# A change to a kernel

A Trainium2 kernel in raw Bass. Each change is traced through the code before it is run; then its result is given, and at the end why.

## The inputs

From the reference program:

~~~python
D_MODEL = 1024
BATCH = 1
SEQ = 512
DEPTH = 1
DEC_BATCH = 1
DEC_SEQ = 1024
PAST_LEN = 128
RMS_EPS = 1e-6
ATT_HEADS = 4
ATT_QK_DIM = 64
ATT_V_DIM = 2 * ATT_QK_DIM
ATT_WIDTH = ATT_HEADS * ATT_V_DIM
ROPE_DIM = ATT_QK_DIM // 4
ROPE_THETA = 500000.0
Q_BLOCK = 128
SSM_HEADS = 8
SSM_HEAD_DIM = 64
SSM_WIDTH = SSM_HEADS * SSM_HEAD_DIM
SSM_GROUPS = 2
SSM_STATE = 128
CONV_WIDTH = 5
CHUNK = 128
DT_MIN = 0.001
DT_MAX = 0.1
MIX_WIDTH = ATT_WIDTH + SSM_WIDTH
Q_COLS = ATT_HEADS * 2 * ATT_QK_DIM
K_COLS = ATT_HEADS * 2 * ATT_QK_DIM
V_COLS = ATT_WIDTH
Z_COLS = SSM_WIDTH
XBC_COLS = SSM_WIDTH + 2 * SSM_GROUPS * SSM_STATE
DT_COLS = 2 * SSM_HEADS
IN_COLS = Q_COLS + K_COLS + V_COLS + Z_COLS + XBC_COLS + DT_COLS
IN_SPLITS = (Q_COLS, Q_COLS + K_COLS, Q_COLS + K_COLS + V_COLS,
             Q_COLS + K_COLS + V_COLS + Z_COLS,
             Q_COLS + K_COLS + V_COLS + Z_COLS + XBC_COLS)
N_EXPERTS = 16
EXPERT_FF = 1024
CAPACITY_FACTOR = 2
~~~

The reference program's inputs, by name, type and shape:

~~~text
x_prompt: float32 [1, 512, 1024]
x_sample: float32 [1, 1024, 1024]
norm1_g: float32 [1, 1024]
w_in: float32 [1, 1024, 3088]
lam_qk: float32 [1, 4, 64]
attn_sub_g: float32 [1, 128]
conv_w: float32 [1, 5, 1024]
conv_b: float32 [1, 1024]
dt_bias: float32 [1, 2, 8]
a_log: float32 [1, 2, 8]
d_skip: float32 [1, 8]
ssm_norm_g: float32 [1, 512]
w_out: float32 [1, 1024, 1024]
norm2_g: float32 [1, 1024]
w_router: float32 [1, 1024, 16]
w_gate: float32 [1, 16, 1024, 1024]
w_up: float32 [1, 16, 1024, 1024]
w_down: float32 [1, 16, 1024, 1024]
final_g: float32 [1024]
~~~

## The kernel

This version passes the check below. Parts that the changes do not touch are left out, as marked.

~~~python
from contextlib import ExitStack
import concourse.bass as bass
from concourse import mybir
ALU = mybir.AluOpType
ACT = mybir.ActivationFunctionType
AX = mybir.AxisListType
F32 = mybir.dt.float32
F32R = mybir.dt.float32r
BF16 = mybir.dt.bfloat16
U32 = mybir.dt.uint32
P = 128
D = 1024
KT = D // P
CW = 256
BLK = 512
TPB = BLK // P
EPS = 1e-6
# ... lines 18 to 20 left out
NE = 16
# ... lines 22 to 24 left out
SEQS = [(0, 8, (0, 1), 128), (8, 4, (2,), 64)]
NT = 12
CONV_AT = (2, 4, 7, 9, 12, 14, 17, 19)
FIRST_CHUNK = {0: 0, 1: 13, 2: 30}
FIRST_OUT_CHUNK = (26, 43)
MOE_CHUNK = 47
ECH = 12
TILES = 20
TOK = 192
# ... lines 34 to 42 left out
class Order:
    def __init__(self, engine, sem):
        self.engine, self.sem, self.n = engine, sem, 0
    def step(self, ins):
        self.n += 1
        ins.then_inc(self.sem, 1)
    def wait(self):
        self.engine.wait_ge(self.sem, self.n)
    def link(self, ins):
        self.step(ins)
        self.wait()
def hybrid_encoder(nc, x, w_in, w_out, w_moe, params, consts, rope, gains, y):
# ... lines 55 to 57 left out
    def at(name, kb, shape, dt=F32):
        return nc.alloc_sbuf_tensor_at(name, shape, dt, offset=base + int(kb * KB) // 32 * 32)
    def sem(name):
        return ctx.enter_context(nc.semaphore(name))
    with ctx:
# ... lines 63 to 101 left out
        sq = [[at(f"sq{s}{i}", 16 + 16 * i + 8 * (1 - FIRST_OUT_CHUNK[s] % 2), [P, 4, BLK]) for i in range(2)]
# ... lines 103 to 105 left out
        mix_hi = at("mix_hi", 48, [P, KT, 1024], F32R)
        mix_lo = at("mix_lo", 96, [P, KT, 1024], F32R)
        x2 = at("x2", 128, [P, 8, D])
        h2 = at("h2", S0, [P, 4, D])
        h2T = at("h2T", 84, [P, 2, KT, P])
# ... lines 111 to 117 stand in the diff
        xT = at("xT", 56, [P, KT, 2 * TOK], F32R)
        hid = at("hid", 68, [P, KT, 2 * TOK], F32R)
        gr = at("gr", 80, [P, 2, TOK])
        ur = at("ur", 82, [P, 2, TOK])
        sg = at("sg", 84, [P, 2, TOK])
        hm = at("hm", 86, [P, 2, TOK])
        ye_s = at("ye_s", 88, [P, D])
        ye_p = at("ye_p", 92, [64, D])
        tp = at("tp", 96, [64, 2, 2 * CW])
        whi_x = at("whi_x", 128, [P, 2, KT, CW], F32R)
        wlo_x = at("wlo_x", 144, [P, 2, KT, CW], F32R)
        wraw_x = at("wraw_x", S0, [P, 2, KT * CW])
# ... lines 130 to 139 left out
        junk = at("junk", 188.5, [P, D], BF16)
# ... lines 141 to 144 left out
        small = at("small", o, [P, 8, NT])
# ... lines 146 to 152 left out
        topv = at("topv", o + 0.9, [NE, TOK])
        topi = at("topi", o + 1.65, [NE, TOK], U32)
        topf = at("topf", o + 2.4, [NE, TOK])
        o += 0.75
        gate_s = at("gate_s", o + 2.4, [P, NE])
        gate_p = at("gate_p", o + 2.5, [64, NE])
        idx_s = at("idx_s", o + 2.6, [P, NE], U32)
        idx_p = at("idx_p", o + 2.7, [64, NE], U32)
        gcur_s = at("gcur_s", o + 2.8, [P, 1])
        gcur_p = at("gcur_p", o + 2.85, [64, 1])
        gi_s = at("gi_s", o + 2.9, [P, 1], U32)
        gi_p = at("gi_p", o + 2.95, [64, 1], U32)
        si_s = at("si_s", o + 3.0, [P, 1], U32)
        si_p = at("si_p", o + 3.05, [64, 1], U32)
        pmark2 = at("pmark2", o + 3.3, [1, 8])
        fi_s = at("fi_s", o + 3.4, [P, 1], U32)
        fi_p = at("fi_p", o + 3.45, [64, 1], U32)
        pmark = at("pmark", o + 3.2, [1, 8])
# ... lines 171 to 176 left out
        psum = ctx.enter_context(nc.psum_tensor("psum", [P, 8 * 512], F32))
        pb = [psum[:, i * 512:(i + 1) * 512] for i in range(8)]
        z_dram = nc.dram_tensor("z_scratch", (3, P, 4, BLK), F32).ap()
        h2_dram = nc.dram_tensor("h2_scratch", (NT * P, D), F32).ap()
# ... lines 181 to 184 left out
        def p_(name, i=None, n=None):
            a, b = PAR[name]
            return par[:, a:b] if i is None else par[:, a + i:a + i + (n or 1)]
        ident = c("ident")
# ... lines 189 to 199 left out
        col_done, col_out, turn_done, rot_out = sem("col_done"), sem("col_out"), sem("turn_done"), sem("rot_out")
        z_out = [sem("z_out0"), sem("z_out1")]
        conv_done, conv_act = sem("conv_done"), sem("conv_act")
        phase_act, phase_dve, phase_pool = sem("phase_act"), sem("phase_dve"), sem("phase_pool")
# ... lines 204 to 223 left out
        att_done, part_out, x0_in = sem("att_done"), sem("part_out"), sem("x0_in")
        x2_in = [sem(f"x2_in{i}") for i in range(4)]
        op_done = sem("op_done")
        ms2_done = sem("ms2_done")
        ss2_done, rms2_done, h2_done, h2_turned, h2T_out = (sem("ss2_done"), sem("rms2_done"), sem("h2_done"),
                                                            sem("h2_turned"), sem("h2T_out"))
        x2_out = [sem(f"x2_out{i}") for i in range(4)]
        h2_out = [sem(f"h2_out{i}") for i in range(4)]
        lg_done = sem("lg_done")
        rt_v, rt_a, rt_p = sem("rt_v"), sem("rt_a"), sem("rt_p")
        own_dve, own_act, own_pool = sem("own_dve"), sem("own_act"), sem("own_pool")
# ... lines 235 to 240 stand in the diff
        sc_s, sc_p = sem("sc_s"), sem("sc_p")
        y_in = [sem(f"y_in{i}") for i in range(4)]
        fss, fms, frms, fy, y_out = sem("fss"), sem("fms"), sem("frms"), sem("fy"), sem("y_out")
        fix_in, fixed, fix_out = sem("fix_in"), sem("fixed"), sem("fix_out")
        end_in, end_s, end_p, end_done, end_out = (sem("end_in"), sem("end_s"), sem("end_p"), sem("end_done"),
                                                   sem("end_out"))
        half_added, adds_done, scattered = sem("half_added"), sem("adds_done"), sem("scattered")
# ... lines 248 to 250 left out
        def chunk_used(eng, g):
            if g < 0:
                return
            for s in (1, 0):
                if g >= FIRST_OUT_CHUNK[s] and (s == 1 or g < FIRST_CHUNK[2]):
                    nt = SEQS[s][1]
                    done = 4 * SEQS[0][1] if s else 0
                    eng.wait_ge(op_done, done + nt * (g - FIRST_OUT_CHUNK[s] + 1))
                    return
            b = max(b for b in range(3) if g >= FIRST_CHUNK[b])
            eng.wait_ge(col_done, NM * b + min(2 * (g - FIRST_CHUNK[b] + 1), NM))
        def turn_bank(t, q):
            return pb[(6, 4)[t % 2] + q]
        def down_banks(half):
# ... lines 265 to 270 stand in the diff
            return pb[(2, 3, 6, 7)[n % 4]]
        LATE = NE - 2
        def final_tile(t):
            if t < 11:
                return fin[:, t % 7, :]
            return moe_raw[0][:, 0:D]
# ... lines 277 to 280 left out
        def chunk_split(eng, e, j):
            eng.wait_ge(w_lo_done, e * ECH + MOE_CHUNK + j + 1)
# ... lines 283 to 308 left out
        def phase(eng, n, but=None):
            for s in (phase_act, phase_dve, phase_pool):
                if s is not but:
                    eng.wait_ge(s, n)
        @block.sync
        def _(sp):
# ... lines 315 to 342 left out
            def load_moe(e, j):
                sp.wait_ge(w_lo_done, e * ECH + (MOE_CHUNK + j + 1))
# ... lines 345 to 359 left out
            for j in range(ECH):
                load_moe(LATE, j)
                if j == 5:
                    sp.wait_ge(scattered, LATE + 1)
# ... lines 364 to 383 left out
        def _(pool):
# ... lines 385 to 392 left out
            for s, (t0, nt, blocks, cap) in enumerate(SEQS):
                ph = 7 * s
                L = nt * P
# ... lines 396 to 433 left out
                def q_lo(a, pieces):
                    h, i = (4 * a) // nt, (4 * a) % nt
                    for c_, half in pieces:
                        pool.wait_ge(qhi_done, 4 * (t0 + a) + Q_PIECES.index((c_, half)) + 1)
                        rows = slice(64 * c_, 64 * c_ + 64)
                        pool.tensor_tensor(qhl[64 * half:64 * half + 64, a % 2, 2 + c_, :],
                                           qT[rows, h, i * P:i * P + BLK],
                                           qhl[rows, a % 2, c_, :].bitcast(F32), ALU.subtract).then_inc(qlo_done, 1)
# ... lines 442 to 450 left out
                for cc in range(nt):
# ... lines 452 to 455 left out
                    for d in range(2):
                        ins = pool.tensor_tensor(
# ... lines 458 to 490 left out
                for k in (1, 3):
                    pool.wait_ge(mix_hi_done, KT * s + k + 1)
# ... lines 493 to 504 left out
                for j in range(nt):
                    t = t0 + j
                    pool.wait_ge(h2_done, t + 1)
                    if t >= 4:
                        pool.wait_ge(x2_out[t % 4], 16 * (t // 4))
                    pool.dma_start(acc_dram[t * P:(t + 1) * P, :], x2[:, j, :]).then_inc(x2_out[t % 4], 16)
                    pool.dma_start(h2_dram[t * P:(t + 1) * P, :], h2[:, t % 4, :]).then_inc(h2_out[t % 4], 16)
                for i in range(4):
# ... lines 513 to 531 stand in the diff
            def expert(e):
                pool.wait_ge(xturn, (e + 1) * 4)
                gather(e + 1)
# ... lines 535 to 541 stand in the diff
                pool.tensor_tensor(pmark[:, 0:1], pmark[:, 1:2], pmark[:, 2:3], ALU.add).then_inc(adds_done, 1)
                pool.indirect_dma_start(out=acc_dram, in_=ye_s[:, :], in_offset=None, compute_op=ALU.add,
                                        out_offset=bass.IndirectOffsetOnAxis(ap=si_s[:, 0:1], axis=0)
                                        ).then_inc(sc_s, 16)
                pool.indirect_dma_start(out=acc_dram, in_=ye_p[:, :], in_offset=None, compute_op=ALU.add,
                                        out_offset=bass.IndirectOffsetOnAxis(ap=si_p[:, 0:1], axis=0)
                                        ).then_inc(sc_p, 16)
                pool.wait_ge(sc_s, e * 16 + 16)
# ... lines 550 to 559 stand in the diff
                expert(e)
            expert(LATE)
            def rows_at(ap):
                return bass.IndirectOffsetOnAxis(ap=ap[:, 0:1], axis=0)
            pool.indirect_dma_start(out=fix_s[:, :], out_offset=None, in_=acc_dram, in_offset=rows_at(si_s)
                                    ).then_inc(fix_in, 16)
            pool.indirect_dma_start(out=fix_p[:, :], out_offset=None, in_=acc_dram, in_offset=rows_at(si_p)
                                    ).then_inc(fix_in, 16)
            pool.wait_ge(xturn, 4 * NE)
            pool.indirect_dma_start(out=xe_s[:, :], out_offset=None, in_=acc_dram, in_offset=rows_at(gi_s)
# ... lines 570 to 588 left out
        def _(act):
# ... lines 590 to 592 left out
            def split(g):
                act.wait_ge(raw_in[g % 2], 16 * (g // 2 + 1))
                chunk_used(act, g - 2)
                act.activation(whi[:, g % 2, :, :], wraw[:, g % 2, :].rearrange("p (k n) -> p k n", k=KT), ACT.Copy
                               ).then_inc(w_hi_done, 1)
            def rms(t):
# ... lines 599 to 602 left out
                act.activation(small[:, 2, t:t + 1], small[:, 1, t:t + 1], ACT.Sqrt).then_inc(rms_done, 1)
# ... lines 604 to 610 left out
            def end():
# ... lines 612 to 614 left out
                act.activation(mark[0:1, 4:5], mark[0:1, 5:6], ACT.Copy).then_inc(phase_act, 1)
            def use_table(function):
                tables.append(function)
                act.activation(mark2[0:1, len(tables):len(tables) + 1], mark2[0:1, 0:1], function)
            def squares(act, s, a):
# ... lines 620 to 624 left out
                act.activation(osq[:, :].rearrange("p (t n) -> p t n", t=4), oatt[:, i:i + 4, h * P:(h + 1) * P],
                               ACT.Square).then_inc(o_squared, 1)
# ... lines 627 to 630 left out
            act.activation(lamt[:, 2:4], lamt[:, 0:2], ACT.Exp).then_inc(own_act, 1)
            act.activation(stat[:, 0, :], p_("a_log"), ACT.Exp).then_inc(own_act, 1)
# ... lines 633 to 636 left out
            for s, (t0, nt, blocks, cap) in enumerate(SEQS):
                ph = 7 * s
                L = nt * P
# ... lines 640 to 699 left out
                for u in range(4 * nt + 2):
                    U = 4 * t0 + u
                    if u < 4 * nt:
                        sl = prob[s][u % 2]
                        for c_ in range(2):
# ... lines 705 to 707 left out
                            act.activation(sl[:, c_, 0:L], psum[:, 1024 * c_:1024 * c_ + L], ACT.Exp,
                                           bias=ostat[:, 0, 2 * (u % 2) + c_:2 * (u % 2) + c_ + 1],
                                           accum_out=ostat[:, 1, 2 * (u % 2) + c_:2 * (u % 2) + c_ + 1]
                                           ).then_inc(exp_done, 1)
                    if u >= 2:
                        w = u - 2
                        W = 4 * t0 + w
# ... lines 715 to 718 left out
                    if u == 2:
                        act.wait_ge(dt_v, 4 * s + 1)
                        act.activation(dts[:, 2, 0:16 * nt], dts[:, 1, 0:16 * nt], ACT.Exp).then_inc(dt_a, 1)
# ... lines 722 to 733 left out
                act.activation(asum[:, 2, 0:4 * nt], asum[:, 1, 0:4 * nt], ACT.Sqrt).then_inc(orms_done, 1)
                for i in range(nt):
                    act.wait_ge(ot_done, t0 + i + 1)
                    act.activation(qT[:, :, i * P:(i + 1) * P], pb[i % 2][:, :].rearrange("p (h n) -> p h n", h=4),
                                   ACT.Copy, scale=lamt[:, 8:9]).then_inc(ot_out, 1)
# ... lines 739 to 742 left out
                act.activation(dts[:, 8, 0:16 * nt], dts[:, 3, 0:16 * nt], ACT.Exp).then_inc(own_act, 1)
                act.activation(dts[:, 9, 0:16 * nt], dts[:, 4, 0:16 * nt], ACT.Exp).then_inc(dt_a, 1)
# ... lines 745 to 762 left out
                def row_exp(n4):
# ... lines 764 to 767 left out
                    act.activation(er[s][:, n % 4, :], row_bank(n), ACT.Exp).then_inc(e_done, 1)
# ... lines 769 to 791 left out
                for k in range(4):
                    act.activation(mix_hi[:, k, 0:L], qT[:, k, 0:L], ACT.Copy).then_inc(mix_hi_done, 1)
                phase(act, ph + 4, phase_act)
                for q in range(2 * nh):
                    g, hf = q // nh, q % nh
                    for i in range(2):
                        act.activation(sq[s][q // 2][:, 2 * (q % 2) + i, :], xbc[:, 2 * g + i, 2 + hf * BLK:2 + (hf + 1) * BLK],
                                       ACT.Square).then_inc(sq_done, 1)
                for k in range(4, KT):
                    act.activation(mix_hi[:, k, 0:L], xbc[:, k - 4, 2:2 + L], ACT.Copy, scale=p_("ssm_g", k - 4)
                                   ).then_inc(mix_hi_done, 1)
                end()
                phase(act, ph + 5, phase_act)
                act.wait_ge(nsum_done, s + 1)
                act.activation(sums[0:64 * nh, :], pb[6][0:64 * nh, :], ACT.Copy).then_inc(sums_out, 1)
                act.wait_ge(nms_done, s + 1)
                act.activation(dts[:, 1, 0:2 * nt], dts[:, 0, 0:2 * nt], ACT.Sqrt).then_inc(nrms_done, 1)
                for jo in range(4):
                    split(FIRST_OUT_CHUNK[s] + jo + 1)
# ... lines 811 to 830 stand in the diff
                                act.wait_ge(lg_done, t - 1)
# ... lines 832 to 845 stand in the diff
                for kk in pairs:
                    act.wait_ge(xturn, n * 4 + kk + 1)
                    act.activation(xT[:, 2 * kk:2 * kk + 2, 0:TOK], turned(kk), ACT.Copy).then_inc(xhi_done, 1)
            def final_square(n):
                if n < NT:
                    act.wait_ge(y_in[n % 4], 16 * (n // 4 + 1))
                    src, out = final_tile(n), small[:, 0, n:n + 1]
                elif n < 14:
                    act.wait_ge(fix_in, 32)
                    src, out = ((fix_s[:, :], small[:, 4, 0:1]), (fix_p[:, :], small[0:64, 4, 1:2]))[n - 12]
                else:
                    half, i = (0, 0, 1, 1)[n - 14], (0, 1, 1, 0)[n - 14]
                    cols = slice(half * BLK, (half + 1) * BLK)
# ... lines 859 to 863 left out
                act.activation(junk[0:src.shape[0], 0:src.shape[1]], src, ACT.Square, accum_out=out).then_inc(fss, 1)
            def roots(n, src, out):
                act.wait_ge(fms, n)
                act.activation(out, src, ACT.Sqrt).then_inc(frms, 1)
# ... lines 868 to 884 left out
            def expert(e, last, unrolled=True):
                act.activation(mark2[0:1, 15:16], mark2[0:1, 0:1], ACT.Silu)
                for j in range(ECH):
# ... lines 888 to 894 left out
                    if j < 8 and j % 2:
                        for ft in range(2):
                            act.wait_ge(red_done, e * 16 + 4 + 2 * (j - 1) + ft + 1)
                            act.wait_ge(hm_done, e * 8 + 2 + j - 1)
                            act.activation(sg[:, ft, :], gr[:, ft, :], ACT.Silu).then_inc(silu_done, 1)
                    if j in (2, 4, 6, 7):
                        f0 = j - 2 if j < 7 else 6
                        for ft in range(2):
                            act.wait_ge(hm_done, e * 8 + 2 + f0 + ft + 1)
                            act.activation(hid[:, f0 + ft, 0:TOK], hm[:, ft, :], ACT.Copy).then_inc(hhi_done, 1)
# ... lines 905 to 908 left out
                    if j in (9, 11) and last:
                        half = (j - 9) // 2
                        act.wait_ge(tile_done, e * TILES + 2 + 16 + (2 if half == 0 else 3))
                        act.activation(tp[:, half, :], down_banks(half)[1][64:P, :], ACT.Copy).then_inc(tp_done, 1)
# ... lines 913 to 916 left out
                        else:
                            final_square(16)
                            roots(5, small[0:64, 5, 5:6], small[0:64, 6, 5:6])
                            final_square(17)
                            roots(6, small[:, 5, 3:4], small[:, 6, 3:4])
                    elif j in (9, 11):
                        half = (j - 9) // 2
                        bank_s, bank_p = down_banks(half)
                        act.wait_ge(tile_done, e * TILES + 2 + used(j))
                        if half == 0:
                            act.wait_ge(cur_ready, e + 1)
                        act.activation(tp[:, half, :], bank_p[64:P, :], ACT.Copy).then_inc(tp_done, 1)
                        act.activation(ye_s[:, half * BLK:(half + 1) * BLK], bank_s, ACT.Copy,
# ... lines 930 to 937 stand in the diff
            expert(NE - 1, True)
        @block.vector
        def _(dve):
            own = Order(dve, own_dve)
            tt, ts, stt = dve.tensor_tensor, dve.tensor_scalar, dve.scalar_tensor_tensor
            def split(g):
                dve.wait_ge(w_hi_done, g + 1)
                tt(wlo[:, g % 2, :, :], wraw[:, g % 2, :].rearrange("p (k n) -> p k n", k=KT),
                   whi[:, g % 2, :, :].bitcast(F32), ALU.subtract).then_inc(w_lo_done, 1)
            def end():
                dve.memset(mark[0:1, 8:9], 0.0).then_inc(phase_dve, 1)
            def normed(t):
                dve.wait_ge(ss_done, t + 1)
                ts(small[:, 1, t:t + 1], small[:, 0, t:t + 1], 1.0 / D, EPS, ALU.mult, ALU.add).then_inc(ms_done, 1)
# ... lines 952 to 955 left out
            def tokens_lo(t):
                for q in range(2):
                    dve.wait_ge(ht_hi_done, 2 * t + q + 1)
                    at_ = (slice(None), slice(4 * q, 4 * q + 4), slice(t % TPB * P, t % TPB * P + P))
                    tt(ht_lo[at_], turn_bank(t, q).rearrange("p (k n) -> p k n", k=4),
                       ht_hi[at_].bitcast(F32), ALU.subtract).then_inc(ht_lo_done, 1)
            def choose(s, n):
                L, o_ = SEQS[s][1] * P, 128 * s + 8 * n
# ... lines 964 to 967 left out
            def chosen(s):
                cols = slice(128 * s, 128 * s + SEQS[s][3])
# ... lines 970 to 994 left out
            for s, (t0, nt, blocks, cap) in enumerate(SEQS):
                ph = 7 * s
                L = nt * P
# ... lines 998 to 1001 left out
                for b in blocks:
# ... lines 1003 to 1010 left out
                    def second_step(m):
# ... lines 1012 to 1014 left out
                        if m < 16:
# ... lines 1016 to 1025 left out
                            tt(dst, tmp[:, 0, :], tmp[:, 1, :], ALU.add).then_inc(rot_out, 1)
# ... lines 1027 to 1066 left out
                W = 16 * nt
                sl = slice(0, W)
# ... lines 1069 to 1091 left out
                def weights(w):
                    W = 4 * t0 + w
                    sl, o2 = prob[s][w % 2], 2 * (w % 2)
# ... lines 1095 to 1163 left out
                def rows_split():
# ... lines 1165 to 1167 left out
                    for q in range(nt // 2):
                        at_ = 64 * (q % 2)
# ... lines 1170 to 1209 left out
                def combined(cc):
# ... lines 1211 to 1216 left out
                    own.wait()
# ... lines 1218 to 1239 left out
                def att_lo(k):
                    dve.wait_ge(mix_hi_done, KT * s + k + 1)
# ... lines 1242 to 1248 left out
                for k in range(4, KT):
                    dve.wait_ge(mix_hi_done, KT * s + k + 1)
                    stt(out=mix_lo[:, k, 0:L], in0=xbc[:, k - 4, 2:2 + L], scalar=p_("ssm_g", k - 4),
                        in1=mix_hi[:, k, 0:L].bitcast(F32), op0=ALU.mult, op1=ALU.subtract).then_inc(mix_lo_v, 1)
# ... lines 1253 to 1262 left out
                def residual(jo, i):
                    u = nt * jo + i
                    n = 3 * (4 * t0 + u)
                    if u == 0:
                        dve.wait_ge(x0_in, 16 * (s + 1))
                    if jo == 1 and i % 2 == 0:
                        dve.wait_ge(x2_in[i // 2], 16 * (s + 1))
                    a = x2[:, i, jo * CW:(jo + 1) * CW]
                    dve.wait_ge(att_done, 4 * t0 + u + 1)
                    tt(a, a if jo else x0[:, i, :], att_part(nt, jo, i), ALU.add).then_inc(part_out, 1)
                    dve.wait_ge(op_done, 4 * t0 + u + 1)
                    dve.wait_ge(part_out, n + 1)
                    stt(out=a, in0=ssm_part(nt, jo, i, 0), scalar=dts[:, 2, 2 * i:2 * i + 1], in1=a,
                        op0=ALU.mult, op1=ALU.add).then_inc(part_out, 1)
                    dve.wait_ge(part_out, n + 2)
                    stt(out=a, in0=ssm_part(nt, jo, i, 1), scalar=dts[:, 2, 2 * i + 1:2 * i + 2], in1=a,
                        op0=ALU.mult, op1=ALU.add).then_inc(part_out, 1)
                for jo in range(3):
                    for i in range(nt):
                        residual(jo, i)
                        if i == 0:
                            split(FIRST_OUT_CHUNK[s] + jo + 1)
# ... lines 1285 to 1293 stand in the diff
                        if t >= 4:
                            dve.wait_ge(h2_out[t % 4], 16 * (t // 4))
                            dve.wait_ge(h2_turned, 2 * (t - 3))
# ... lines 1297 to 1315 stand in the diff
                dve.wait_ge(rt_a, s + 1)
# ... lines 1317 to 1323 stand in the diff
                if s == 0:
                    tokens_lo(8)
                    tokens_lo(9)
                    end()
                    continue
                for n in range(cap // 8):
# ... lines 1330 to 1345 stand in the diff
            def next_indices(e1):
                dve.tensor_copy(gi_s[:, :], idx_s[:, bass.ds(e1, 1)])
                dve.tensor_copy(gi_p[:, :], idx_p[:, bass.ds(e1, 1)]).then_inc(idx_ready, 1)
            def turned_out(n, pairs):
                for kk in pairs:
                    dve.wait_ge(xhi_done, n * 4 + kk + 1)
                    tt(xT[:, 2 * kk:2 * kk + 2, TOK:2 * TOK],
                       turned(kk), xT[:, 2 * kk:2 * kk + 2, 0:TOK].bitcast(F32), ALU.subtract).then_inc(xlo_done, 1)
            def mean_squares(a, b):
                ts(small[:, 1, a:b], small[:, 0, a:b], 1.0 / D, EPS, ALU.mult, ALU.add).then_inc(fms, 1)
# ... lines 1356 to 1390 left out
            def end_half(e, half, i):
                bank_s, bank_p = down_banks(half)
                cols = slice(half * BLK, (half + 1) * BLK)
# ... lines 1394 to 1403 left out
            def expert(e, last, unrolled=True):
                for j in range(ECH):
                    if j == 0 and not last:
                        dve.wait_ge(xs_in, e * 16 + 16)
                        dve.wait_ge(xp_in, e * 16 + 16)
# ... lines 1409 to 1415 left out
                    elif j == 7:
                        dve.wait_ge(scattered, e + 1)
# ... lines 1418 to 1421 left out
                        dve.tensor_copy(si_p[:, :], idx_p[:, bass.ds(e, 1)]).then_inc(cur_ready, 1)
                    if not (last and j >= ECH - 2):
                        i = j + 2
                        dve.wait_ge(w_hi_done, e * ECH + MOE_CHUNK + i + 1)
                        tt(moe_lo[i % 4], moe_raw[i % 4].rearrange("p (k n) -> p k n", k=KT),
                           moe_hi[i % 4].bitcast(F32), ALU.subtract).then_inc(w_lo_done, 1)
# ... lines 1428 to 1433 left out
                    if j < 8 and j % 2:
                        for ft in range(2):
# ... lines 1436 to 1439 left out
                            tt(hm[:, ft, :], sg[:, ft, :], ur[:, ft, :], ALU.mult).then_inc(hm_done, 1)
# ... lines 1441 to 1451 left out
                    if j in (9, 11) and last:
# ... lines 1453 to 1465 left out
                        else:
                            for n, (rows, a, col) in enumerate(((64, xe_p, 5), (P, xe_s, 3))):
# ... lines 1468 to 1472 left out
                                own.link(dve.reciprocal(small[0:rows, 7, col:col + 1], small[0:rows, 6, col:col + 1]))
                                stt(out=a[0:rows, :], in0=a[0:rows, :], scalar=small[0:rows, 7, col:col + 1],
                                    in1=gain[0:rows, :], op0=ALU.mult, op1=ALU.mult).then_inc(end_done, 1)
                    elif j in (9, 11):
                        half = (j - 9) // 2
                        dve.wait_ge(tp_done, e * 2 + half + 1)
                        a = ye_p[:, half * BLK:(half + 1) * BLK]
                        tt(a, down_banks(half)[1][0:64, :], tp[:, half, :], ALU.add).then_inc(half_added, 1)
                        dve.wait_ge(half_added, e * 2 + half + 2)
# ... lines 1482 to 1490 stand in the diff
            expert(LATE, False)
            expert(NE - 1, True)
        @block.tensor
        def _(pe):
            mm = pe.matmul
            pe.wait_ge(cst_in, 16)
            pe.wait_ge(par_in, 16)
            def split3(out, wh, wl, xh, xl, first, final, **kw):
                mm(out, wh, xh, start=first, stop=False, **kw)
                mm(out, wh, xl, start=False, stop=False, **kw)
                return mm(out, wl, xh, start=False, stop=final, **kw)
# ... lines 1502 to 1513 left out
            for s, (t0, nt, blocks, cap) in enumerate(SEQS):
                ph = 7 * s
                L = nt * P
                if s:
                    phase(pe, ph)
                for b in blocks:
                    def column_tile(m, toks):
                        g = FIRST_CHUNK[b] + m // 2
                        cols = slice(P, 2 * P) if (m % 2 or m == 24) else slice(0, P)
# ... lines 1523 to 1553 left out
                    for m in range(NM):
# ... lines 1555 to 1560 left out
                        column_tile(m, late if m < 2 else slice(0, BLK)).then_inc(col_done, 1)
# ... lines 1562 to 1567 left out
                for u in range(4 * nt + 3):
                    U = 4 * t0 + u
                    if u < 4 * nt:
                        h, i = u // nt, u % nt
                        for c_ in range(2):
# ... lines 1573 to 1578 left out
                            for q in range(L // BLK):
                                kk = khl[:, h % 2, c_, q * BLK:(q + 1) * BLK]
                                sl = qhl[:, (u // 4) % 2, :, (u % 4) * P:(u % 4 + 1) * P]
# ... lines 1582 to 1659 left out
                def diff_of(n4):
# ... lines 1661 to 1666 left out
                    at_ = 32 * b + 4 * u
# ... lines 1668 to 1717 left out
                pe.wait_ge(w_lo_done, FIRST_OUT_CHUNK[s] + 1)
# ... lines 1719 to 1736 left out
                def project(jo, i):
# ... lines 1738 to 1745 left out
                    if jo:
                        pe.wait_ge(part_out, 12 * t0 + before_att)
                        part(att_part(nt, jo, i), jo, i, range(4)).then_inc(att_done, 1)
                    if before_ssm:
                        pe.wait_ge(part_out, 12 * t0 + before_ssm)
                    part(ssm_part(nt, jo, i, 0), jo, i, (4, 5))
                    part(ssm_part(nt, jo, i, 1), jo, i, (6, 7)).then_inc(op_done, 1)
                for jo in range(3):
                    pe.wait_ge(w_lo_done, FIRST_OUT_CHUNK[s] + jo + 1)
# ... lines 1755 to 1765 stand in the diff
                        for q in range(2):
                            for kk in range(4):
                                k = 4 * q + kk
# ... lines 1769 to 1802 stand in the diff
                pe.wait_ge(xs_in, n * 16 + 16)
                pe.wait_ge(xp_in, n * 16 + 16)
                for kk in pairs:
                    if kk >= 2:
                        pe.wait_ge(xlo_done, n * 4 + kk - 1)
                    for i in range(2):
                        k = 2 * kk + i
                        bank = pb[6 + kk % 2]
                        pe.transpose(bank[:, 2 * i * P:(2 * i + 1) * P], xe_s[:, k * P:(k + 1) * P], ident)
                        last = pe.transpose(bank[:, (2 * i + 1) * P:(2 * i + 2) * P], xe_p[:, k * P:(k + 1) * P],
                                            ident)
                    last.then_inc(xturn, 1)
            def expert(e, last_one):
                pe.wait_ge(xlo_done, e * 4 + 4)
                for j in range(8):
                    hi, lo = moe_hi[j % 4], moe_lo[j % 4]
                    pe.wait_ge(w_lo_done, e * ECH + MOE_CHUNK + j + 1)
# ... lines 1820 to 1822 left out
                    for ft in range(2):
# ... lines 1824 to 1826 left out
                        cols = slice(ft * P, (ft + 1) * P)
# ... lines 1828 to 1836 left out
                for half in range(2):
                    hi, lo = down_hi[half], down_lo[half]
                    bank_s, bank_p = down_banks(half)
                    pe.wait_ge(w_lo_done, e * ECH + MOE_CHUNK + 10 + 2 * half)
# ... lines 1841 to 1847 left out
                    def down_prompt():
                        for k in range(KT):
                            mm(bank_p, hid[:, k, P:256], hi[:, :, k, :], start=(k == 0), stop=False)
                            last = mm(bank_p, hid[:, k, P:256], lo[:, :, k, :], start=False, stop=(k == KT - 1))
                        last.then_inc(tile_done, 1)
                    if last_one and half:
                        down_prompt()
                        down_sample()
                    else:
                        down_sample()
# ... lines 1858 to 1864 stand in the diff
def _chunks(w, cols):
    import numpy as np
    return np.stack([np.ascontiguousarray(w[:, c0:c0 + 256].reshape(8, 128, 256).transpose(1, 0, 2)).reshape(128, 2048)
                     for c0 in cols])
def _shape_constants():
    import numpy as np
    i = np.arange(128)
    ident = np.eye(128, dtype=np.float32)
# ... lines 1873 to 1890 left out
def kernel(x_prompt, x_sample, norm1_g, w_in, lam_qk, attn_sub_g, conv_w, conv_b, dt_bias, a_log, d_skip, ssm_norm_g,
# ... lines 1892 to 1901 left out
    cols = [0, 256, 512, 768]
# ... lines 1903 to 1926 left out
~~~

## The check

Each version is built for the chip and then run in the instruction-level simulator with its race detector on. The run must end, and the outputs must be finite and agree with the reference within bounds. A version can fail by a data race, a semaphore race, a deadlock, NaN or inf, wrong values, a read of memory that it has not written, or a refusal by the build. The simulator fills memory that was never written with NaN and refuses most reads of bytes that still belong to an earlier tile.

## Change 1, to the kernel above

~~~diff
--- before.py
+++ after.py
@@ -111,7 +111,6 @@
         gain2 = at("gain2", 92, [P, D])
         aff = at("aff", 80, [P, P])
         aff2 = at("aff2", 80.5, [P, P])
-        lgT = at("lgT", 124, [NE, 1024])
         affT = at("affT", 120, [NE, 1024])
         xe_s = at("xe_s", 48, [P, D])
         xe_p = at("xe_p", 52, [P, D])
@@ -235,6 +234,7 @@
         idx_ready, cur_ready = sem("idx_ready"), sem("cur_ready")
         xs_in, xp_in = sem("xs_in"), sem("xp_in")
         xturn, xhi_done, xlo_done = sem("xturn"), sem("xhi_done"), sem("xlo_done")
+        first_turn, first_hi, first_lo = sem("first_turn"), sem("first_hi"), sem("first_lo")
         tile_done, red_done, silu_done, hm_done = sem("tile_done"), sem("red_done"), sem("silu_done"), sem("hm_done")
         hhi_done, hlo_done = sem("hhi_done"), sem("hlo_done")
         ys_done, tp_done, yp_done = sem("ys_done"), sem("tp_done"), sem("yp_done")
@@ -265,6 +265,11 @@
             return (pb[4], pb[5]) if half == 0 else (pb[2], pb[3])
         def turned(kk):
             return pb[6 + kk % 2].rearrange("p (k n) -> p k n", k=2)[:, :, 0:TOK]
+        def first_bank(kk):
+            return pb[(6, 7, 0, 1)[kk]]
+        def first_banks(q, cols):
+            at_ = (6, 0)[q] * 512
+            return psum[:, at_:at_ + 1024].rearrange("p (k n) -> p k n", k=4)[:, :, cols]
         def used(j):
             return 2 * (j + 1) if j < 8 else 16 + 2 * ((j - 8) // 2 + 1)
         def row_bank(n):
@@ -513,19 +518,31 @@
                     pool.wait_ge(x2_out[i], 16 * (t0 + nt) // 4)
                     pool.wait_ge(h2_out[i], 16 * (t0 + nt) // 4)
                 pool.memset(mark[0:1, 0:1], 0.0).then_inc(phase_pool, 1)
+                if s:
+                    phase(pool, ph + 6)
+                    pool.memset(pmark[:, :], 0.0).then_inc(own_pool, 1)
+                    pool.memset(pmark2[:, :], 0.0).then_inc(scattered, 1)
+                    own.n += 1
+                    own.wait()
+                    pool.wait_ge(idx_ready, 1)
+                    pool.tensor_tensor(pmark[:, 0:1], pmark[:, 1:2], pmark[:, 2:3], ALU.add).then_inc(adds_done, 1)
+                    pool.indirect_dma_start(out=xe_s[:, :], out_offset=None, in_=h2_dram,
+                                            in_offset=bass.IndirectOffsetOnAxis(ap=gi_s[:, 0:1], axis=0)
+                                            ).then_inc(xs_in, 16)
+                    pool.memset(xe_p[64:P, :], 0.0).then_inc(hm_done, 1)
                 pool.memset(mark[0:1, 1:2], 0.0).then_inc(phase_pool, 1)
                 if s == 0:
                     load_tile(10)
                     load_tile(11)
             phase(pool, 14, phase_pool)
             def gather(e1, first=False):
+                pool.wait_ge(adds_done, 1 if first else e1 * 2)
+                pool.wait_ge(idx_ready, 2 if first else e1 + 2)
+                pool.tensor_tensor(pmark[:, 0:1], pmark[:, 1:2], pmark[:, 2:3], ALU.add).then_inc(adds_done, 1)
                 if not first:
-                    pool.wait_ge(adds_done, e1 * 2 - 1)
-                pool.wait_ge(idx_ready, e1 + 1)
-                pool.tensor_tensor(pmark[:, 0:1], pmark[:, 1:2], pmark[:, 2:3], ALU.add).then_inc(adds_done, 1)
-                pool.indirect_dma_start(out=xe_s[:, :], out_offset=None, in_=h2_dram,
-                                        in_offset=bass.IndirectOffsetOnAxis(ap=gi_s[:, 0:1], axis=0)
-                                        ).then_inc(xs_in, 16)
+                    pool.indirect_dma_start(out=xe_s[:, :], out_offset=None, in_=h2_dram,
+                                            in_offset=bass.IndirectOffsetOnAxis(ap=gi_s[:, 0:1], axis=0)
+                                            ).then_inc(xs_in, 16)
                 pool.indirect_dma_start(out=xe_p[0:64, :], out_offset=None, in_=h2_dram,
                                         in_offset=bass.IndirectOffsetOnAxis(ap=gi_p[:, 0:1], axis=0)
                                         ).then_inc(xp_in, 16)
@@ -535,7 +552,7 @@
                 pool.wait_ge(cur_ready, e + 1)
                 pool.wait_ge(ys_done, e * 2 + 3)
                 pool.wait_ge(yp_done, e * 2 + 2)
-                pool.wait_ge(adds_done, e * 2 + 2)
+                pool.wait_ge(adds_done, e * 2 + 3)
                 if e is LATE:
                     for i in range(4):
                         pool.wait_ge(y_in[i], 16)
@@ -550,10 +567,6 @@
                 pool.wait_ge(sc_p, e * 16 + 16)
                 pool.wait_ge(scattered, e + 1)
                 pool.tensor_tensor(pmark[:, 3:4], pmark[:, 1:2], pmark[:, 2:3], ALU.add).then_inc(scattered, 1)
-            pool.memset(pmark[:, :], 0.0).then_inc(own_pool, 1)
-            pool.memset(pmark2[:, :], 0.0).then_inc(scattered, 1)
-            own.n += 1
-            own.wait()
             gather(0, True)
             pool.dma_start(gain[:, :], gains[2]).then_inc(gain_in, 16)
             with pool.Fori(0, LATE) as e:
@@ -811,20 +824,9 @@
                     if s == 0 and jo == 1:
                         rms(8)
                         rms(9)
-                for i in range(nt + 4):
-                    if i < nt:
-                        act.wait_ge(part_out, 3 * (4 * t0 + 3 * nt + i + 1))
-                        if t0 + i:
-                            act.wait_ge(ss2_done, t0 + i)
-                        act.activation(junk[:, :], x2[:, i, :], ACT.Square, accum_out=small[:, 0, i:i + 1]
-                                       ).then_inc(ss2_done, 1)
-                    if 1 <= i <= nt:
-                        act.wait_ge(ms2_done, t0 + i)
-                        act.activation(small[:, 2, i - 1:i], small[:, 1, i - 1:i], ACT.Sqrt).then_inc(rms2_done, 1)
-                    if i == nt:
-                        use_table(ACT.Exp)
-                    if 3 <= i < nt + 3:
-                        t = t0 + i - 3
+                for i in range(nt + 2):
+                    if i >= 2:
+                        t = t0 + i - 2
                         for q in range(2):
                             act.wait_ge(h2_turned, 2 * t + q + 1)
                             if t >= 2:
@@ -832,14 +834,30 @@
                             act.activation(h2T[:, t % 2, 4 * q:4 * q + 4, :],
                                            pb[6 + q][:, :].rearrange("p (k n) -> p k n", k=4), ACT.Copy
                                            ).then_inc(h2T_out, 1)
+                    if i < nt:
+                        act.wait_ge(part_out, 3 * (4 * t0 + 3 * nt + i + 1))
+                        if t0 + i:
+                            act.wait_ge(ss2_done, t0 + i)
+                        act.activation(junk[:, :], x2[:, i, :], ACT.Square, accum_out=small[:, 0, i:i + 1]
+                                       ).then_inc(ss2_done, 1)
+                        act.wait_ge(ms2_done, t0 + i + 1)
+                        act.activation(small[:, 2, i:i + 1], small[:, 1, i:i + 1], ACT.Sqrt).then_inc(rms2_done, 1)
+                    if i == nt - 1:
+                        use_table(ACT.Exp)
                 end()
                 phase(act, ph + 6, phase_act)
-                act.wait_ge(rt_v, 3 * s + 2)
+                act.wait_ge(rt_v, 2 * s + 1)
                 act.activation(aff[:, 0:16 * nt], aff[:, 0:16 * nt], ACT.Exp).then_inc(rt_a, 1)
                 if s == 0:
                     act.wait_ge(op_done, 4 * nt)
                     tokens_hi(8)
                     tokens_hi(9)
+                else:
+                    split(MOE_CHUNK + 1)
+                    act.wait_ge(first_turn, 1)
+                    for q in range(2):
+                        act.activation(xT[:, 4 * q:4 * q + 4, 0:P], first_banks(q, slice(0, P)), ACT.Copy
+                                       ).then_inc(first_hi, 1)
                 end()
             phase(act, 14, phase_act)
             def turned_out(n, pairs):
@@ -930,8 +948,10 @@
                                        scale=gcur_s[:, 0:1]).then_inc(ys_done, 1)
                     if j == 9 and not last:
                         turned_out(e + 1, (2, 3))
-            split(MOE_CHUNK + 1)
-            turned_out(0, range(4))
+            for q in range(2):
+                act.wait_ge(xturn, 2 * q + 2)
+                act.activation(xT[:, 4 * q:4 * q + 4, P:TOK], first_banks(q, slice(P, TOK)), ACT.Copy
+                               ).then_inc(xhi_done, 2)
             with act.Fori(0, LATE) as e:
                 expert(e, False, False)
             expert(LATE, False)
@@ -1285,9 +1305,18 @@
                         if s == 0 and jo == 1 and i in (2, 5):
                             normed(8 if i == 2 else 9)
                 dve.wait_ge(gain_in, 16 * (s + 2))
-                for i in range(nt + 2):
-                    if i >= 2:
-                        j = i - 2
+                for i in range(nt + 1):
+                    if i < nt:
+                        residual(3, i)
+                    if i == 0:
+                        split(FIRST_OUT_CHUNK[s] + 4)
+                    if s and i == 2:
+                        dve.wait_ge(rt_p, 2)
+                        own.step(dve.tensor_copy(gate_s[:, :], pb[5][:, 0:NE]))
+                        own.link(dve.tensor_copy(idx_s[:, :], pb[5][:, 16:16 + NE]))
+                        dve.tensor_copy(gi_s[:, :], idx_s[:, 0:1]).then_inc(idx_ready, 1)
+                    if i >= 1:
+                        j = i - 1
                         t = t0 + j
                         dve.wait_ge(rms2_done, t + 1)
                         own.link(dve.reciprocal(small[:, 3, j:j + 1], small[:, 2, j:j + 1]))
@@ -1297,19 +1326,13 @@
                         stt(out=h2[:, t % 4, :], in0=x2[:, j, :], scalar=small[:, 3, j:j + 1], in1=gain2[:, :],
                             op0=ALU.mult, op1=ALU.mult).then_inc(h2_done, 1)
                     if i < nt:
-                        residual(3, i)
-                    if i == 0:
-                        split(FIRST_OUT_CHUNK[s] + 4)
-                    if 1 <= i <= nt:
-                        dve.wait_ge(ss2_done, t0 + i)
-                        ts(small[:, 1, i - 1:i], small[:, 0, i - 1:i], 1.0 / D, EPS, ALU.mult, ALU.add
+                        dve.wait_ge(ss2_done, t0 + i + 1)
+                        ts(small[:, 1, i:i + 1], small[:, 0, i:i + 1], 1.0 / D, EPS, ALU.mult, ALU.add
                            ).then_inc(ms2_done, 1)
                 dve.wait_ge(lg_done, t0 + nt)
                 end()
                 phase(dve, ph + 6, phase_dve)
-                dve.tensor_copy(lgT[:, 0:L], psum[0:NE, 2048:2048 + L]).then_inc(rt_v, 1)
-                dve.wait_ge(rt_p, 2 * s + 1)
-                lg = pb[0][:, sl].rearrange("p (t n) -> p t n", n=NE)
+                lg = pb[4][:, sl].rearrange("p (t n) -> p t n", n=NE)
                 af = aff[:, sl].rearrange("p (t n) -> p t n", n=NE)
                 own.link(dve.tensor_reduce(aff2[:, 0:nt], lg, AX.X, ALU.max))
                 tt(af, lg, aff2[:, 0:nt].unsqueeze(2).to_broadcast([P, nt, NE]), ALU.subtract).then_inc(rt_v, 1)
@@ -1317,7 +1340,7 @@
                 own.link(dve.tensor_reduce(aff2[:, 16:16 + nt], af, AX.X, ALU.add))
                 own.link(dve.reciprocal(aff2[:, 32:32 + nt], aff2[:, 16:16 + nt]))
                 tt(af, af, aff2[:, 32:32 + nt].unsqueeze(2).to_broadcast([P, nt, NE]), ALU.mult).then_inc(rt_v, 1)
-                dve.wait_ge(rt_p, 2 * s + 2)
+                dve.wait_ge(rt_p, 2 * s + 1)
                 for q in range(L // 512):
                     own.step(dve.tensor_copy(affT[:, q * 512:(q + 1) * 512], pb[2 + q][0:NE, :]))
                 own.wait()
@@ -1330,16 +1353,14 @@
                     choose(s, n)
                 chosen(s)
                 dve.memset(mark[0:1, 9:10], 0.0).then_inc(rt_v, 1)
-                dve.wait_ge(rt_p, 5)
-                for i, (gate, idx) in enumerate(((gate_s, idx_s), (gate_p, idx_p))):
-                    n = SEQS[i][3]
-                    own.step(dve.tensor_copy(gate[:, :], pb[4 + i][0:n, 0:NE]))
-                    own.link(dve.tensor_copy(idx[:, :], pb[4 + i][0:n, 16:16 + NE]))
+                dve.wait_ge(rt_p, 4)
+                own.step(dve.tensor_copy(gate_p[:, :], pb[5][0:64, 0:NE]))
+                own.link(dve.tensor_copy(idx_p[:, :], pb[5][0:64, 16:16 + NE]))
+                dve.tensor_copy(gi_p[:, :], idx_p[:, 0:1]).then_inc(idx_ready, 1)
                 end()
             phase(dve, 14, phase_dve)
             dve.memset(mark[0:1, 10:11], 0.0).then_inc(tile_done, 2)
             dve.memset(mark[0:1, 11:12], 0.0).then_inc(red_done, 4)
-            dve.memset(xe_p[64:P, :], 0.0).then_inc(hm_done, 1)
             dve.memset(mark[0:1, 12:13], 0.0).then_inc(hm_done, 1)
             dve.memset(mark[0:1, 13:14], 0.0).then_inc(ys_done, 1)
             dve.memset(mark[0:1, 14:15], 0.0).then_inc(half_added, 1)
@@ -1482,9 +1503,17 @@
                         ts(a, a, gcur_p[:, 0:1], None, ALU.mult).then_inc(yp_done, 1)
                     if j == 9 and not last:
                         turned_out(e + 1, (2, 3))
-            next_indices(0)
+            def first_low(q, at_):
+                cols = slice(TOK + at_.start, TOK + at_.stop)
+                return tt(xT[:, 4 * q:4 * q + 4, cols], first_banks(q, at_),
+                          xT[:, 4 * q:4 * q + 4, at_].bitcast(F32), ALU.subtract)
+            for q in range(2):
+                dve.wait_ge(first_hi, q + 1)
+                first_low(q, slice(0, P)).then_inc(first_lo, 1)
             split(MOE_CHUNK + 1)
-            turned_out(0, range(4))
+            for q in range(2):
+                dve.wait_ge(xhi_done, 2 * q + 2)
+                first_low(q, slice(P, TOK)).then_inc(xlo_done, 2)
             with dve.Fori(0, LATE) as e:
                 expert(e, False, False)
             dve.wait_ge(gain_in, 16 * 4)
@@ -1755,11 +1784,15 @@
                     for i in range(nt):
                         project(jo, i)
                 pe.wait_ge(w_lo_done, FIRST_OUT_CHUNK[s] + 4)
-                for i in range(nt + 4):
+                for i in range(nt + 3):
                     if i < nt:
                         project(3, i)
-                    if 3 <= i < nt + 3:
-                        t = t0 + i - 3
+                    if s and i == 1:
+                        pe.wait_ge(part_out, 12 * t0 + 9 * nt)
+                        pe.transpose(pb[5][:, 0:NE], topv[:, 0:P], ident[0:NE, 0:NE])
+                        pe.transpose(pb[5][:, 16:16 + NE], topf[:, 0:P], ident[0:NE, 0:NE]).then_inc(rt_p, 1)
+                    if 2 <= i < nt + 2:
+                        t = t0 + i - 2
                         pe.wait_ge(h2_done, t + 1)
                         if t > t0:
                             pe.wait_ge(h2T_out, 2 * t)
@@ -1769,34 +1802,33 @@
                                 last = pe.transpose(pb[6 + q][:, kk * P:(kk + 1) * P], h2[:, t % 4, k * P:(k + 1) * P],
                                                     ident)
                             last.then_inc(h2_turned, 1)
-                    if i >= 4:
-                        j = i - 4
+                    if i >= 3:
+                        j = i - 3
                         pe.wait_ge(h2T_out, 2 * (t0 + j) + 2)
                         for k in range(KT):
-                            last = mm(psum[0:NE, 2048 + j * P:2048 + (j + 1) * P], p_("router", k * NE, NE),
-                                      h2T[:, (t0 + j) % 2, k, :], start=(k == 0), stop=(k == KT - 1))
+                            last = mm(pb[4][:, j * NE:(j + 1) * NE], h2T[:, (t0 + j) % 2, k, :],
+                                      p_("router", k * NE, NE), start=(k == 0), stop=(k == KT - 1))
                         last.then_inc(lg_done, 1)
                 phase(pe, ph + 6)
                 if s == 0:
                     turn_tokens(8)
-                pe.wait_ge(rt_v, 3 * s + 1)
-                for i in range(nt):
-                    last = pe.transpose(pb[0][:, i * NE:(i + 1) * NE], lgT[:, i * P:(i + 1) * P], ident[0:NE, 0:NE])
-                last.then_inc(rt_p, 1)
+                pe.wait_ge(rt_v, 2 * s + 1)
                 if s == 0:
                     turn_tokens(9)
-                pe.wait_ge(rt_v, 3 * s + 3)
+                pe.wait_ge(rt_v, 2 * s + 2)
                 for i in range(nt):
                     last = pe.transpose(pb[2 + i // 4][0:NE, (i % 4) * P:(i % 4 + 1) * P], aff[:, i * NE:(i + 1) * NE],
                                         ident)
                 last.then_inc(rt_p, 1)
-            pe.wait_ge(rt_v, 7)
-            for i in range(2):
-                n = SEQS[i][3]
-                cols = slice(128 * i, 128 * i + n)
-                pe.transpose(pb[4 + i][0:n, 0:NE], topv[:, cols], ident[0:NE, 0:NE])
-                last = pe.transpose(pb[4 + i][0:n, 16:16 + NE], topf[:, cols], ident[0:NE, 0:NE])
-            last.then_inc(rt_p, 1)
+            pe.wait_ge(xs_in, 16)
+            for k in range(KT):
+                last = pe.transpose(first_bank(k // 2)[:, 2 * (k % 2) * P:2 * (k % 2) * P + P],
+                                    xe_s[:, k * P:(k + 1) * P], ident)
+            last.then_inc(first_turn, 1)
+            pe.wait_ge(rt_v, 5)
+            cols = slice(P, P + 64)
+            pe.transpose(pb[5][0:64, 0:NE], topv[:, cols], ident[0:NE, 0:NE])
+            pe.transpose(pb[5][0:64, 16:16 + NE], topf[:, cols], ident[0:NE, 0:NE]).then_inc(rt_p, 1)
             phase(pe, 14)
             pe.wait_ge(hm_done, 2)
             def turn(n, pairs):
@@ -1858,7 +1890,13 @@
                         down_prompt()
                     if half == 0 and not last_one:
                         turn(e + 1, (2, 3))
-            turn(0, range(4))
+            pe.wait_ge(first_lo, 2)
+            pe.wait_ge(xp_in, 16)
+            for k in range(KT):
+                last = pe.transpose(first_bank(k // 2)[:, (2 * (k % 2) + 1) * P:(2 * (k % 2) + 2) * P],
+                                    xe_p[:, k * P:(k + 1) * P], ident)
+                if k % 4 == 3:
+                    last.then_inc(xturn, 2)
             with pe.Fori(0, NE - 1) as e:
                 expert(e, False)
             expert(NE - 1, True)
~~~

### Trace

1. Hunks in diff order.
 - `lgT` (124 KiB) goes. Semaphores `first_turn`, `first_hi`, `first_lo` and helpers `first_bank`, `first_banks` (banks 6, 7, 0, 1) come.
 - Pool: in s=1, after phase 13, `pmark`/`pmark2` memsets, `idx_ready` 1, an add, the `xe_s` gather and the `xe_p[64:P]` memset. `gather` and `expert` change their `adds_done`/`idx_ready` numbers. The old memsets after phase 14 go.
 - ACT: tail loop retimed (`nt + 2` trips), `rt_v` numbers changed, `split(MOE_CHUNK + 1)` and the sample half of `xT` moved before phase 14, prompt half after it.
 - DVE: tail retimed (`nt + 1`), `gate_s`/`idx_s`/`gi_s` made at i == 2, logits read from `pb[4]`, prompt indices later, `first_low` added.
 - PE: tail retimed (`nt + 3`), early `topv`/`topf` transposes into `pb[5]`, router operands swapped, `lgT` transposes dropped, expert 0 turned in two halves.

2. Router product. `mm(pb[4][:, j*NE:(j+1)*NE], h2T[...], router)` has K=128, M=128, N=16, so it gives tokens by experts. Eight tiles fill 128 columns, and `sl` is `slice(0, 16*nt)`. Does `start` at tile j harm tile j-1? The Trainium skill says first_mm clears bits over the bank and not data, and tile j-1 is finished. Values stand.

3. `rt_v`: s=0 gives 1, 2; s=1 gives 3, 4, then the mark memset 5. ACT waits 1, 3; PE waits 1, 2, 3, 4, 5. `rt_p`: s=0 gives 1; s=1 gives 2 (early), 3 (`aff`), 4 (prompt). DVE waits 1, 2, 3, 4. All match.

4. Does `turn_tokens(9)` destroy the logits? `turn_bank(9, q)` is banks 4 and 5. The last DVE read of `pb[4]` is the subtract that increments `rt_v` to 1, and the reduce before it is linked. PE waits `rt_v` 1 first. Ordered.

5. Tail loop, s=0. Trip 0: project, residual, square, `ss2_done` 1, `ms2_done` 1, sqrt. Trip 1: residual(3,1), then `rms2_done` 1, h2 of tile 0, `h2_done` 1, then DVE waits `ss2_done` 2, which ACT gives without waiting on a turn. Trip 2: PE issues project(3,2) and then waits `h2_done` 1, already due from trip 1. ACT waits `h2_turned` 1 and 2, copies, then squares tile 2; DVE waits `ss2_done` 3. No ring. Trip 3: PE waits `h2T_out` 2, turns tile 1, multiplies tile 0, `lg_done` 1. Trip 4: ACT needs `lg_done` ≥ 1 for tile 2, and PE gave it at trip 3. At trip 5 DVE waits `h2_turned` 2 for slot 0, long met. Last: ACT i=9 takes tile 7 and PE i=10 multiplies it. DVE then waits `lg_done` 8. Closed.

6. s=1, early transposes. PE at i=1 waits `part_out` 12*8 + 36 = 132, which is 96 from s=0 plus 36 for jo 0 to 2. DVE is in order, so a `chosen(0)` placed earlier in its stream is finished. Its call is left out, but the printed residual loop holds none. DVE at i=2 waits `rt_p` 2 after residual(3,2). PE issues the transposes before project(3,2), so no cycle. Is bank 5 used by project(3,0), (3,1) or (3,2)? `att_part` and `ssm_part` are left out. The printed wait drains everything before jo=3; the old kernel wrote bank 5 only in s=0 at i=8, after its projections. This cannot be decided from the printed lines.

7. Index chain. `own.link` on `idx_s` precedes the `gi_s` copy, which raises `idx_ready` to 1; the `gi_p` copy raises it to 2. Pool waits 1 before the sample gather and 2 in `gather(0, True)`. For expert e the next gather waits e1+2: 3 at e=0, given by `next_indices(1)`. That call waits `xs_in` 16 and `xp_in` 16 before overwriting `gi_s`/`gi_p`. Good.

8. `adds_done`: early add 1, `gather(0)` 2, `gather(1)` waits 2 and gives 3, `expert(0)` waits 3 and its own add gives 4, `gather(2)` waits 4. For e=14: gather waits 30 and gives 31, expert waits 31. Each wait is met by the immediately prior add. `pmark` is cleared under `own.wait()` before the first add, and `scattered` is 1 before expert 0.

9. Early writes to 48–68 KiB. `xe_s` 48–52, `xe_p` 52–56 and `xT` 56–68 lie over `mix_hi` 48–80. All writers wait for phase 13; DVE's phase 13 follows `part_out`, which follows `op_done`, so PE's reads of `mix_hi` are over. `aff` at 80, `affT` at 120 and `h2T` at 84 do not touch this range. The gather reads `h2_dram` after Pool's `h2_out` waits of 48 on every slot, and the Trainium skill says the full increment means landed data. Reads are safe.

10. `xe_p[64:P]` now comes from Pool, start partition 64, in SBUF. `hm_done` becomes 2 with the DVE mark memset; PE waits 2. Could another DVE increment stand in? DVE's later ones follow ACT's silu, which waits `hm_done` ≥ 2 and phase 14; Pool's phase 14 step follows the memset. No substitution. The gather touches rows 0:64 only.

11. Two-part turn. k=0 to 7 land at 256*k within banks 6, 7, 0, 1: samples at +0, prompt at +128. `first_banks` views 1024 columns as four of 256, so 0:P and P:TOK select the right ones. PE's second set writes the same banks; could it meet ACT or DVE reading? PE waits `first_lo` 2, which follows both `first_low` reads and hence both `first_hi`. Then `xturn` 2 releases ACT on 6, 7 while PE writes 0, 1. `xhi_done` 2 lets DVE read 6, 7 while ACT reads 0, 1. No shared bank at any time.

12. Totals: `xturn` 4, `xhi_done` 4, `xlo_done` 4, as the expert waits want. Pool's `gather(1)` waits `xturn` 4, after all reads of `xe_s` and `xe_p`. PE `expert(0)` waits `xlo_done` 4 before reusing banks 0 and 1. First use of banks 0 and 1 by the turn follows phase 13, so projection parts are drained.

13. ACT before phase 14 waits `first_turn`. PE reaches it after `rt_v` 4 and `xs_in` 16; DVE gives `rt_v` 4 after ACT's `Exp`, which is issued earlier; Pool needs only phase 13 and `idx_ready` 1. No cycle. `split(48)` needs `op_done` 32+16 = 48, met, and the raw chunk 48. Its SP load is left out; the slot is free once chunk 46 is split, but whether SP holds it behind phase 14 is not printed.

14. `pb[5]` second use: PE waits `rt_v` 5, after DVE's read at i=2. `gate_p` and `idx_p` read rows 0:64 after `rt_p` 4. Fine.

15. Weighing: every printed count and bank agrees. The two residual risks are bank 5 against jo=3 projections and the SP load of chunk 48. The riskiest visible access is the second set of transposes into banks still read by two engines, closed by `pe.wait_ge(first_lo, 2)`. The forecast is a pass.

Verdict before the run: it passes the check (chance of passing: 77 in 100).

### Result

The version passed the check. It also gave the right result on a Trainium2 chip.

## Why change 1 passed

A near version failed with a data race:

~~~text
PsumBankConflict: PSUM bank conflict (core 0): PE WRITE(psum) and the earlier DVE READ(psum) both use PSUM bank 4, partitions 0-31, and nothing orders them: the earlier instruction is DVE instruction #637 and engine PE is only synchronized with DVE instructions through #636.
Prior Instruction I-4805 : DVE TensorReduce wait:S[phase_pool]>=6 out=[dt.float32@aff2_106_set:[[128, 128], [1, 8]]] in=[dt.float32@psum_set+2048:[[4096, 128], [16, 8], [1, 16]]] op=AluOpType.max axis=AxisListType.X  update:S[own_dve]++1
[cut]
~~~

From that version to this one:

~~~diff
--- before.py
+++ after.py
@@ -1813,4 +1813,5 @@
                 if s == 0:
                     turn_tokens(8)
+                pe.wait_ge(rt_v, 2 * s + 1)
                 if s == 0:
                     turn_tokens(9)
~~~

At `ph + 6` of the first sequence the logits of eight tiles lie in bank 4, and DVE reads them there through `lg = pb[4][:, sl]`: first the max reduce, then the subtract. After `turn_tokens(8)` PE runs `turn_tokens(9)`, and `turn_bank(9, q)` gives banks 4 and 5. The line that keeps them apart is `pe.wait_ge(rt_v, 2 * s + 1)` in front of it. The reduce is passed through `own.link`, so it is complete before the subtract starts, and the subtract carries `.then_inc(rt_v, 1)`. At `rt_v` 1 both reads of bank 4 are over.

The near version differs only by that line. Its message names a PE write and the DVE `TensorReduce` with `op=AluOpType.max`, `wait:S[phase_pool]>=6` and an input of 8 by 16 values at `psum_set+2048`. That is this reduce in the first sequence. PE was ordered only through DVE instruction #636, one before it. `turn_tokens(8)` may stay ahead of the wait, because its banks are 6 and 7.

The Trainium skill's PSUM page states the rule: a TensorE write and a VectorE read of one bank and quadrant at once raise a collision error. The message names bank 4 and partitions 0-31, which are one such quadrant.

The trace in hindsight. The forecast was right. Step 4 decided the case the near version tests: banks 4 and 5, both DVE reads, `rt_v` 1. Step 15 ranked another access, the prompt transposes behind `first_lo`, as riskiest; step 11 closes that one correctly.

Step 6 is false in "wrote bank 5 only in s=0 at i=8". The old router wrote bank 5 at i = 8 to 11 (j = 4 to 7), and the old prompt transposes wrote `pb[5]` as well.

Step 6 also rested on the left-out `att_part`, `ssm_part` and `chosen(0)`, and step 13 on the left-out SP load of chunk 48. Steps 7 and 12 leaned on unprinted lines for the `next_indices` call and the experts' use of banks 0 and 1. The pass settles these for the check.

To carry over. When a result is moved to be read straight from a PSUM bank, find the next TensorE write to that bank and check that its wait is met only after the last VectorE read, here the linked reduce and the subtract that raises `rt_v`.
